# A change to a kernel

A Trainium2 kernel in Tile. Each change is traced through the code before it is run; then its result is given, and at the end why.

## The inputs

From the reference program:

~~~python
D_MODEL = 1024
BATCH = 1
SEQ = 256
DEPTH = 1
MEM_LEN = 256
CHUNK = 128
SG_GROUPS = 8
SG_GROUP_DIM = 64
SG_WIDTH = SG_GROUPS * SG_GROUP_DIM
MLA_HEADS = 8
MLA_NOPE = 64
MLA_ROPE = 32
MLA_V = 64
MLA_QK = MLA_NOPE + MLA_ROPE
MLA_Q_RANK = 384
MLA_KV_RANK = 256
MLA_WIDTH = MLA_HEADS * MLA_V
MEM_HEADS = 4
MEM_HEAD_DIM = 128
MEM_WIDTH = MEM_HEADS * MEM_HEAD_DIM
N_BRANCH = 3
D_FF = 2816
ROPE_BASE = 10000.0
EPS = 1e-6
Q_BLOCK = 128
NEG = -1e30
COL_U = 0
COL_V = COL_U + SG_WIDTH
COL_CQ = COL_V + SG_WIDTH
COL_CKV = COL_CQ + MLA_Q_RANK
COL_KR = COL_CKV + MLA_KV_RANK
COL_QM = COL_KR + MLA_ROPE
COL_GATE = COL_QM + MEM_WIDTH
IN_COLS = COL_GATE + N_BRANCH * D_MODEL
GRID_W = 64
CTX_LEN = 256
N_MIXERS = 2
CONV_WIDTH = 3
GLA_HEADS = 4
GLA_DK_TOT = D_MODEL // 2
GLA_DV_TOT = D_MODEL
GLA_DK = GLA_DK_TOT // GLA_HEADS
GLA_DV = GLA_DV_TOT // GLA_HEADS
GLA_GATE_RANK = 16
GLA_TAU = 16.0
GLA_CHUNK = 64
D_FF_2 = -(-8 * D_MODEL // (3 * 256)) * 256
N_ADA = 6
def setup_inputs(seed=0):
    out = dict(first_inputs(seed))
    for name, value in second_inputs(seed + 1).items():
        if name != "x":
            out[name + "_2"] = value
    return out
def setup_inputs(seed=0):
    import zlib
    import numpy as np
    out = dict(_drawn_inputs(seed))
    spreads = {}
    factors = {'b_gate': 8.0,
     'sg_ln_g': 28.644,
     'sg_ln_b': 64.0,
     'mla_cq_norm': 8.0,
     'mla_ckv_norm': 8.0,
     'mla_q_norm': 8.0,
     'mla_k_norm': 8.0,
     'mem_norm': 8.0,
     'mem_q_norm': 8.0,
     'mem_k_norm': 8.0,
     'ffn2_norm': 3.046,
     'ada_b_2': 3.959,
     'norm1_g_2': 5.463,
     'norm2_g_2': 64.0,
     'final_g_2': 7.825,
     'sg_b': 5.055}
    for name, (base, spread) in spreads.items():
        noise = np.random.default_rng([zlib.crc32(name.encode()), seed]).standard_normal(out[name].shape)
        drawn = base * np.exp(spread * noise) if base else spread * noise
        out[name] = __import__('jax').numpy.asarray(drawn.astype(out[name].dtype))
    for name, factor in factors.items():
        out[name] = (out[name] * factor).astype(out[name].dtype)
    return out
~~~

## The kernel

This version passes the check below. Parts that the changes do not touch are left out, as marked.

~~~python
from contextlib import ExitStack
import concourse.bass as bass
import concourse.tile as tile
from concourse import mybir
from concourse._compat import with_exitstack
from concourse.masks import make_identity
F32 = mybir.dt.float32
F32R = mybir.dt.float32r
I32 = mybir.dt.int32
AF = mybir.ActivationFunctionType
ALU = mybir.AluOpType
AX = mybir.AxisListType
PSUM = bass.MemoryType.PSUM
T = 256
D = 1024
KD = 8
FF = 2816
KF = 22
EPS = 1e-6
NEG = -1e30
H = 8
QK = 96
MH = 4
ROPE_INV = [
# ... lines 25 to 27 left out
TWO_PI_PARTS = (6.28125, 0.00193023681640625, 5.066394805908203e-06, 3.968374073792802e-09)
_ROUND = 12582912.0
WR = 5
WARM = (9, 8)
class Unit:
    def __init__(self, weights, pe, before=None, uses=()):
        self.weights, self.pe, self.before, self.uses = weights, pe, before, uses
        self.urgent = False
@with_exitstack
def block_kernel(ctx: ExitStack, tc: tile.TileContext, A: dict, out: bass.AP):
    nc = tc.nc
    act = nc.scalar.activation
    tt = nc.vector.tensor_tensor
    stt = nc.vector.scalar_tensor_tensor
# ... lines 42 to 44 left out
    ADD, SUB, MUL, MAX = ALU.add, ALU.subtract, ALU.mult, ALU.max
    ctx.enter_context(tc.manual_schedule())
    pers = ctx.enter_context(tc.tile_pool(name="pers", bufs=1))
    wp = ctx.enter_context(tc.tile_pool(name="wp", bufs=3))
    sm = ctx.enter_context(tc.tile_pool(name="sm", bufs=2))
    ps = ctx.enter_context(tc.tile_pool(name="ps", bufs=8, space=PSUM))
    def bank(shape):
        return ps.tile(shape, F32, tag="bank", name="bank")
    def small(n, tag, bufs=2):
        return sm.tile([128, n], F32, tag=tag, name=tag, bufs=bufs)
    M = (slice(0, 128), slice(128, 256))
    def wsrc(w, k0, k1, c0, c1):
        return w[128 * k0:128 * k1, c0:c1].rearrange("(k p) f -> p k f", p=128)
    class Weight:
        def __init__(self, src, a, b, gain=None):
            self.src, self.a, self.b, self.gain = src, a, b, gain
        def load(self):
            if self.src is None:
                return
            self.raw = wp.tile([128, self.a, self.b], F32, tag="raw", name="raw")
            nc.sync.dma_start(self.raw, self.src)
        def split(self):
# ... lines 67 to 69 left out
            self.hi = wp.tile([128, a, self.b], F32R, tag="whi", name="whi")
            self.lo = wp.tile([128, a, self.b], F32R, tag="wlo", name="wlo")
# ... lines 72 to 87 left out
    def mm3(o, sh, sl, mh, ml, start, stop):
        mm(o, sh, mh, start=start, stop=False)
        mm(o, sh, ml, start=False, stop=False)
        mm(o, sl, mh, start=False, stop=stop)
    def kouter(groups, mh, ml, n, ks=None):
        for k in (range(n) if ks is None else ks):
            for p, w, cs in groups:
                mm3(p, w.hi[:, k, cs], w.lo[:, k, cs], mh(k), ml(k), k == 0, k == n - 1)
    def tokmajor(p, sh, sl, w, t, k0, n, cs=slice(None)):
        s = slice(128 * t, 128 * t + 128)
        for k in range(k0, k0 + w.a):
            wh, wl = w.hi[:, k - k0, cs], w.lo[:, k - k0, cs]
            mm(p, sh(k)[:, s], wh, start=(k == 0), stop=False)
            mm(p, sh(k)[:, s], wl, start=False, stop=False)
            mm(p, sl(k)[:, s], wh, start=False, stop=(k == n - 1))
    sides = []
    state = {"split": 0, "load": 0, "real": 0}
    def side(g):
        sides.append(g)
        return g
    def wait(n):
        for _ in range(n):
            yield
    def step_sides():
        for g in list(sides):
            try:
                next(g)
            except StopIteration:
                sides.remove(g)
    def finish(g):
        for _ in g:
            pass
        if g in sides:
            sides.remove(g)
    def loads(n):
        while state["load"] < min(n, len(stream)):
            stream[state["load"]].load()
            state["load"] += 1
    def splits(limit):
        while state["split"] < len(stream):
            w = stream[state["split"]]
            real = isinstance(w, Weight)
            if real and state["real"] >= limit:
                return
            state["split"] += 1
            state["real"] += real
            yield from w.split()
            loads(state["split"] + 3)
    def plan(units):
        real = []
        for n, u in enumerate(units):
            stream.extend(u.weights)
            real.extend(w for w in u.weights if isinstance(w, Weight))
            for w in (*u.weights, *u.uses):
                w.until = n
            u.last = len(real)
        for n, u in enumerate(units):
            u.free = next((i for i, w in enumerate(real) if w.until > n), len(real))
    def run(units):
        for u in units:
            if u.before is not None:
                u.before()
            finish(splits(u.last))
            post = None
            gen = u.pe(*[w for w in u.weights if isinstance(w, Weight)])
            for r in gen:
                if r is not None:
                    post = r
                else:
                    step_sides()
            if u.urgent and post is not None:
                for _ in post:
                    pass
                post = None
            jobs = [j for j in (splits(u.free + 3), post) if j is not None]
            while jobs:
                for j in list(jobs):
# ... lines 165 to 169 left out
    ident = pers.tile([128, 128], F32, name="ident")
    make_identity(nc, ident)
    ones = pers.tile([128, 128], F32, name="ones")
    nc.vector.memset(ones, 1.0)
    warm = small(1, "warm", 1)
    act(warm, ones[:, 0:1], AF.Silu)
    def rsqrt(dst, ssum, n, scale):
        a, h, t = small(n, "rq_a"), small(n, "rq_h"), small(n, "rq_t")
        i = sm.tile([128, n], I32, tag="rq_i", name="rq_i")
        ts(a, ssum, scale, EPS, op0=MUL, op1=ADD)
        ts(i, a.bitcast(I32), 1, None, op0=ALU.arith_shift_right)
        ts(h, a, -0.5, None, op0=MUL)
        ts(dst.bitcast(I32), i, -1, 0x5F3759DF, op0=MUL, op1=ADD)
        for _ in range(3):
            tt(t, dst, dst, op=MUL)
            tt(t, t, h, op=MUL)
            stt(dst, t, 1.5, dst, op0=ADD, op1=MUL)
    xT = pers.tile([128, KD, T], F32, name="xT")
    NX = T + 2
    X = {}
    def xparts():
        X["h"] = pers.tile([128, KD, NX], F32R, tag="xhi", name="xhi")
        X["l"] = pers.tile([128, KD, NX], F32R, tag="xlo", name="xlo")
    def parts_of(h, l, n=T):
        return (lambda k: h[:, k, 0:n]), (lambda k: l[:, k, 0:n])
    def feed(rows):
        for k, g in rows:
            act(X["h"][:, k, 0:T], xT[:, k, :], AF.Copy, scale=g)
        yield
        for k, g in rows:
            stt(X["l"][:, k, 0:T], xT[:, k, :], g, X["h"][:, k, 0:T].bitcast(F32), op0=MUL, op1=SUB)
        for k, g in rows:
            if k == 0:
                X["sq"] = sm.tile([128, T], F32, tag="sqacc", name="sqacc")
                act(X["sq"], xT[:, k, :], AF.Square)
            else:
                sq = sm.tile([128, T], F32, tag="sq", name="sq")
# ... lines 207 to 209 left out
    def norm_col():
        pc = bank([128, 2])
        for t in range(2):
            mm(pc[:, t:t + 1], X["sq"][:, 128 * t:128 * t + 128], ones[:, 0:1], start=True, stop=True)
        rc = small(2, "rcol")
        rsqrt(rc, pc, 2, 1.0 / D)
        X["rc"] = rc
        X["rw"] = []
        for t in range(2):
            rw = sm.tile([128, 128], F32, tag="rw", name="rw")
            ts(rw, ones, rc[:, t:t + 1], None, op0=MUL)
            X["rw"].append(rw)
    def norm_row(half=False):
        pb = bank([128, T])
        for t in range(2):
            mm(pb[:, 128 * t:128 * t + 128], X["rw"][t], ident, start=True, stop=True)
        X["rb"] = sm.tile([128, T], F32, tag="rb", name="rb", bufs=1)
        act(X["rb"], pb, AF.Copy)
        if half:
            X["rh"] = sm.tile([128, T], F32, tag="rh", name="rh", bufs=1)
            act(X["rh"], pb, AF.Copy, scale=0.5)
    def bc2(ap, n=2):
        return ap.unsqueeze(1).to_broadcast([128, n, T])
    prow = pers.tile([128, 128], F32, name="prow")
    prow2 = pers.tile([40, 128], F32, name="prow2")
    pcol = pers.tile([128, 128], F32, name="pcol")
    pcol2 = pers.tile([128, 40], F32, name="pcol2")
    silc = pers.tile([128, 8], F32, name="silc")
    COL = {}
    at = 0
    VECS = (("mix_norm", 8), ("mem_norm", 8), ("ffn2_norm", 8), ("norm1_g_2", 8), ("norm2_g_2", 8),
# ... lines 241 to 245 left out
    NROW = at
    def load_params():
        for name, n in VECS:
            src = A[name]
            if name == "sg_b":
                src = src[0]
            elif name == "conv_w_2":
                src = src[0].rearrange("t (n p) -> (t n) p", p=128)
            else:
                src = src[0].rearrange("(n p) -> n p", p=128)
            nc.gpsimd.dma_start(prow[COL[name]:COL[name] + n, :], src)
        nc.gpsimd.dma_start(prow2, A["ada_b_2"][0, 0:5120].rearrange("(n p) -> n p", p=128))
    def params():
        pt = bank([128, NROW])
        nc.tensor.transpose(pt, prow[:NROW, :], ident[:NROW, :NROW])
        nc.vector.tensor_copy(pcol[:, 0:NROW], pt)
        pt = bank([128, 40])
        nc.tensor.transpose(pt, prow2, ident[:40, :40])
        nc.vector.tensor_copy(pcol2, pt)
        act(silc, pcol[:, COL["c_2"]:COL["c_2"] + 8], AF.Silu)
    def col(name, i=0):
        return pcol[:, COL[name] + i:COL[name] + i + 1]
    adac = pers.tile([128, 40], F32, name="adac")
    ACC = {}
    class Ada:
        def __init__(self, c, k2):
            self.c, self.k2 = c, k2
        def load(self):
            self.raw = wp.tile([128, 2, 1024], F32, tag="raw", name="araw")
            nc.sync.dma_start(self.raw, wsrc(A["ada_w_2"][0], 2 * self.k2, 2 * self.k2 + 2,
                                             1024 * self.c, 1024 * self.c + 1024))
        def split(self):
            for j in range(2):
                k = 2 * self.k2 + j
                if k == 0:
                    if "done" in ACC:
                        finish(ACC["done"])
                    ACC["a"] = sm.tile([128, 1024], F32, tag="adacc", name="adacc", bufs=1)
# ... lines 284 to 289 left out
        def done(self, acc):
            yield from wait(8)
            if self.c < 5:
                part = small(8, "adp")
# ... lines 294 to 306 left out
    g1p = pers.tile([128, 8], F32, name="g1p")
    g2p = pers.tile([128, 8], F32, name="g2p")
    stage = {}
    def open_pool(name, bufs):
        stage[name] = tc.tile_pool(name=name, bufs=bufs)
        return stage[name].__enter__()
    def close_pool(*names):
        for name in names:
            stage.pop(name).__exit__(None, None, None)
    H_ = {}
    def swiglu_post(pg, pu, i, n):
        rr = bc2(X["rb"], n)
        gr = H_["tmp"].tile([128, 2, T], F32, tag="gr", name="gr")[:, 0:n, :]
        tt(gr, pg, rr, op=MUL)
        act(gr, gr, AF.Silu)
        yield
        tt(gr, gr, pu, op=MUL)
        hh, hl = H_["hh"][:, i:i + n, :], H_["hl"][:, i:i + n, :]
        act(hh, gr, AF.Copy)
        yield
        tt(hl, gr, hh.bitcast(F32), op=SUB)
    def open_hid(n):
        def f():
            H_["tmp"] = open_pool("tmp" + n, 2)
            hid = H_["pool"] = open_pool("hid" + n, 1)
            H_["hh"] = hid.tile([128, KF, T], F32R, name="hh")
            H_["hl"] = hid.tile([128, KF, T], F32R, name="hl")
        return f
    def ffn_up_units(w, n, first=None):
        us = []
        banks = {}
        def wt(j):
            return [Weight(wsrc(w, 0, 8, c0 + 256 * j, c0 + 256 * j + 256), 8, 256) for c0 in (0, FF)]
        def pe0(*ws):
            b = [[bank([128, T]) for m in range(2)] for _ in ws]
            banks[0] = b
            kouter([(b[q][m], ws[q], M[m]) for q in range(2) for m in range(2)], *parts_of(X["h"], X["l"]), KD)
            yield
        def post0(pg, pu):
            norm_row(True)
            for m in range(2):
                yield from swiglu_post(banks[0][0][m].unsqueeze(1), banks[0][1][m].unsqueeze(1), m, 1)
            yield from swiglu_post(pg, pu, 2, 2)
        def pe(j, q):
            def f(wt_):
                p = bank([128, 2, T])
                banks[j, q] = p
                for m in range(2):
                    kouter([(p[:, m, :], wt_, M[m])], *parts_of(X["h"], X["l"]), KD)
                    if m == 0:
                        yield
                if j == 1 and q == 0:
                    norm_col()
                elif q == 1:
                    pg = banks.pop((j, 0))
                    yield post0(pg, p) if j == 1 else swiglu_post(pg, p, 2 * j, 2)
            return f
        us.append(first(banks) if first else Unit(wt(0), pe0, before=open_hid(n)))
# ... lines 365 to 368 left out
    def ffn_down_units(w, gain, before=None):
        us = []
        banks = {}
        def pe(mp, k0, k1):
            def f(wt_):
                if k0 == 0:
                    banks[mp] = [bank([128, T]) for _ in range(2)]
                hh, hl = H_["hh"], H_["hl"]
                for m in range(2):
                    for k in range(k0, k1):
                        mm3(banks[mp][m], wt_.hi[:, k - k0, M[m]], wt_.lo[:, k - k0, M[m]],
                            hh[:, k, :], hl[:, k, :], k == 0, k == KF - 1)
                    if m == 0:
                        yield
                if k1 == KF:
                    yield post(mp)
            return f
        def post(mp):
            for m in range(2):
                i = 2 * mp + m
                y = H_["tmp"].tile([128, T], F32, tag="y", name="y")
                tt(y, banks[mp][m], X["rh"], op=MUL)
                tt(xT[:, i, :], xT[:, i, :], y, op=ADD)
            yield from feed([(i, gain(i)) for i in (2 * mp, 2 * mp + 1)])
# ... lines 393 to 397 left out
    mkT = pers.tile([128, MH, T], F32, name="mkT")
    mv = pers.tile([128, 2, 512], F32, name="mv")
    MEM = {}
    class MemRows:
        def load(self):
            MEM["raw"] = wp.tile([128, 2, D], F32, tag="raw", name="m_tm")
            nc.sync.dma_start(MEM["raw"], A["mem"][0].rearrange("(t p) f -> p t f", p=128))
        def split(self):
            MEM["side"] = side(mem_prep())
            yield
    def mem_prep():
        for _ in range(4):
            yield
        mp = open_pool("memp", 1)
        raw = MEM["raw"]
        mh = mp.tile([128, KD, T], F32R, name="mh")
        ml = mp.tile([128, KD, T], F32R, name="ml")
        MEM["h"], MEM["l"] = mh, ml
        sh = small(4, "msh", 1)
        for q in range(4):
# ... lines 418 to 426 left out
            junk = H_["tmp"].tile([128, 512], F32, tag="gr", name="junk")
# ... lines 428 to 435 left out
    def mem_units():
        us = []
        w = A["mem_w_kv"][0]
        banks = {}
        def pe(c, k0):
            def f(wt_):
                if k0 == 0:
                    if c == 0:
                        finish(MEM["side"])
                    banks[c] = [bank([128, 512]) for _ in range(2)]
                for t in range(2):
                    tokmajor(banks[c][t], lambda k: MEM["h"][:, k, :], lambda k: MEM["l"][:, k, :], wt_, t, k0, KD)
                    if t == 0:
                        yield
                if k0 == 4:
                    yield post(c)
            return f
        def post(c):
            rm = MEM["r"]
            if c == 1:
                for t in range(2):
                    act(mv[:, t, :], banks[1][t], AF.Copy, scale=rm[:, t:t + 1])
                    yield
                close_pool("memp")
                return
            hs, hr = small(8, "hs"), small(8, "hr")
            for t in range(2):
                sq = H_["tmp"].tile([128, MH, 128], F32, tag="gr", name="sqk")
                act(sq.rearrange("p h d -> p (h d)"), banks[0][t], AF.Square, scale=rm[:, t:t + 1])
                nc.vector.tensor_reduce(hs[:, 4 * t:4 * t + 4], sq, axis=AX.X, op=ADD)
                yield
            rsqrt(hr, hs, 8, 1.0 / 128)
            kn = []
            for t in range(2):
                ts(hr[:, 4 * t:4 * t + 4], hr[:, 4 * t:4 * t + 4], rm[:, t:t + 1], None, op0=MUL)
                z = H_["tmp"].tile([128, MH, 128], F32, tag="gr", name="kn")
                tt(z, banks[0][t].rearrange("p (h d) -> p h d", d=128),
                   hr[:, 4 * t:4 * t + 4].unsqueeze(2).to_broadcast([128, MH, 128]), op=MUL)
                kn.append(z)
                yield
            side(kT_side(kn))
        def kT_side(kn):
            yield from wait(7)
            for t in range(2):
                px = bank([128, MH, 128])
                for h in range(MH):
                    nc.tensor.transpose(px[:, h, :], kn[t][:, h, :], ident)
                act(mkT[:, :, 128 * t:128 * t + 128], px, AF.Copy, scale=col("mem_k_norm"))
# ... lines 484 to 487 left out
    MC = {}
    def mix_consts():
        yield
        pos_i = pers.tile([128, 2], I32, name="pos_i")
        nc.gpsimd.dma_start(pos_i, A["positions"].rearrange("o (t p) -> p (o t)", p=128))
        inv = pers.tile([128, 16], F32, name="inv")
        for j in range(16):
            nc.gpsimd.memset(inv[:, j:j + 1], ROPE_INV[j])
        for n, key in (("mla_q_norm", "qg"), ("mla_k_norm", "kg")):
            MC[key] = pers.tile([128, QK], F32, name=key)
            nc.gpsimd.dma_start(MC[key], A[n][0:1, :].to_broadcast([128, QK]))
        mask = MC["mask"] = pers.tile([128, T], F32, name="mask")
# ... lines 500 to 516 left out
        sin = MC["sin"] = pers.tile([128, 2, 16], F32, name="sin")
        cos = MC["cos"] = pers.tile([128, 2, 16], F32, name="cos")
        act(sin, ang, AF.Sin)
        act(cos, ang, AF.Sin, scale=0.5)
        tt(cos, cos, cos, op=MUL)
        ts(cos, cos, -2.0, 1.0, op0=MUL, op1=ADD)
    def mix_units():
        us = []
        win = A["w_in"][0]
        B = {}
        G = {}
        def w3(shape, dt=F32, name="w3"):
            return B["mx"].tile(shape, dt, tag="w3", name=name, bufs=8)
        def w2(shape, name="w2"):
            return B["mx"].tile(shape, F32, tag="w2", name=name, bufs=6)
        def y4(shape, dt=F32R, name="y4"):
            return B["mx"].tile(shape, dt, tag="y4", name=name, bufs=4)
        def begin():
            B["mx"] = open_pool("mx", 1)
        def zunit(key, c0, c1, k0, post=None, before=None, mid=None, after=None):
            def f(wt_):
                if k0 == 0:
                    B[key] = [bank([128, c1 - c0]) for _ in range(2)]
                hi, lo = parts_of(X["h"], X["l"])
                for t in range(2):
                    tokmajor(B[key][t], hi, lo, wt_, t, k0, KD)
                    if t == 0:
                        yield
                        if mid:
                            mid()
                if after:
                    after()
                if post:
                    yield post()
            us.append(Unit([Weight(wsrc(win, k0, k0 + 4, c0, c1), 4, c1 - c0)], f, before=before))
        def lr_post():
# ... lines 553 to 555 left out
            kr = B["kr"] = B["mx"].tile([128, 2, 32], F32, name="kr")
# ... lines 557 to 574 left out
        def lr_T():
            yield from wait(4)
            z = B["lrz"]
            for q, (key, n) in enumerate((("cq", 3), ("ck", 2))):
# ... lines 579 to 588 left out
        def headchain(zs, g, key, after=()):
            hs, hr = small(16, "hs16"), small(16, "hr16")
            for t in range(2):
                sq = w3([128, H, QK], name="sq")
                ptt(sq, zs[t], zs[t], op=MUL)
                yield from wait(2)
                nc.vector.tensor_reduce(hs[:, 8 * t:8 * t + 8], sq, axis=AX.X, op=ADD)
            yield
            rsqrt(hr, hs, 16, 1.0 / QK)
            dst = B[key] = B["mx"].tile([QK, H, T], F32, name=key)
# ... lines 599 to 604 left out
            for t in range(2):
# ... lines 606 to 615 left out
                tt(x2, r[:, 2], r[:, 3], op=ADD)
                yield from wait(WR)
                for hp in range(2):
                    px = bank([QK, 4, 128])
# ... lines 620 to 623 left out
        def uq_pe(w0, w1):
            ws = (w0, w1)
            B["uq"] = {}
            for t in range(2):
                for c in range(2):
                    p = B["uq"][t, c] = bank([128, 4, QK])
                    tokmajor(p.rearrange("p h d -> p (h d)"), lambda k: B["cqh"][:, k, :], lambda k: B["cql"][:, k, :],
                             ws[c], t, 0, 3)
                yield
            yield uq_post()
        def uq_post():
            zs = []
            for t in range(2):
                z = w3([128, H, QK], name="qz")
                for c in range(2):
                    act(z[:, 4 * c:4 * c + 4, :], B["uq"][t, c], AF.Copy)
                zs.append(z)
                yield
            B["qside"] = side(headchain(zs, MC["qg"], "qT"))
        def ukv_pe(w):
            B["ukv"] = {}
            for t in range(2):
                for c in range(2):
                    p = B["ukv"][t, c] = bank([128, 4, 128])
                    tokmajor(p.rearrange("p h d -> p (h d)"), lambda k: B["ckh"][:, k, :], lambda k: B["ckl"][:, k, :],
                             w, t, 0, 2, slice(512 * c, 512 * c + 512))
                yield
            yield ukv_post()
        def ukv_post():
            zs = []
            vb = B["vb"] = B["mx"].tile([128, 2, H, 64], F32, name="vb")
# ... lines 655 to 681 left out
        def mq_T(zs):
            yield from wait(4)
            mqT = B["mqT"] = B["mx"].tile([128, MH, T], F32, name="mqT")
            for t in range(2):
                px = bank([128, MH, 128])
                for h in range(MH):
                    nc.tensor.transpose(px[:, h, :], zs[t][:, h, :], ident)
                act(mqT[:, :, 128 * t:128 * t + 128], px, AF.Copy, scale=col("mem_q_norm"))
                yield
        def to_parts(y, yh, yl, t):
            px = bank([128, 4, 128])
            for j in range(4):
                nc.tensor.transpose(px[:, j, :], y[:, 128 * j:128 * j + 128], ident)
            s = slice(128 * t, 128 * t + 128)
            act(yh[:, :, s], px, AF.Copy)
            tt(yl[:, :, s], px, yh[:, :, s].bitcast(F32), op=SUB)
        def v_post():
            uv = B["uv"] = B["mx"].tile([128, 4, 512], F32, tag="m8", name="uv")
            for t in range(2):
                act(uv[:, 2 + t, :], B["v"][t], AF.Gelu, scale=X["rc"][:, t:t + 1])
                yield
            B["sg"] = side(sg_side())
        def u_post():
            for t in range(2):
                act(B["uv"][:, t, :], B["u"][t], AF.Gelu, scale=X["rc"][:, t:t + 1])
                yield
            B["udone"] = True
        def sg_side():
# ... lines 710 to 733 left out
            for t in range(2):
# ... lines 735 to 737 left out
                ptt(vt, vt, lnw[1], op=ADD)
            yield from wait(4)
            for q in range(2):
                px = bank([128, 4, 128])
# ... lines 742 to 758 left out
            for t in range(2):
                ptt(mts[t], mts[t], uv[:, t, :], op=MUL)
            yield from wait(3)
            for t in range(2):
                to_parts(mts[t], yh, yl, t)
                yield
        def gate_unit(b, mp, sig=()):
            def f(wt_):
                p = bank([128, 2, T])
                for m in range(2):
                    kouter([(p[:, m, :], wt_, M[m])], *parts_of(X["h"], X["l"]), KD)
                    if m == 0:
                        yield
                yield post(p)
            def post(p):
                g = G[b, mp] = w3([128, 2, T], name="gate")
                tt(g, p, bc2(X["rb"]), op=MUL)
                yield
                for bb in sig:
                    yield from sigmoids(bb)
            c0 = 2208 + 1024 * b + 256 * mp
            us.append(Unit([Weight(wsrc(win, 0, 8, c0, c0 + 256), 8, 256)], f))
        def sigmoids(b):
            for mp in range(4):
                for m in range(2):
                    act(G[b, mp][:, m, :], G[b, mp][:, m, :], AF.Sigmoid, bias=col("b_gate", 8 * b + 2 * mp + m))
                yield
        def branch_units(b, wname, ykey, need, post2=None, before=None):
            def pe(hf):
                def f(wt_):
                    yh, yl = B[ykey]
                    if hf == 0 and b == 0:
                        B["merged"] = B["mx"].tile([128, KD, T], F32, tag="m8", name="merged")
                    pp = []
                    for q in range(2):
                        p = bank([128, 2, T])
                        for m in range(2):
                            cs = slice(256 * q + 128 * m, 256 * q + 128 * m + 128)
                            kouter([(p[:, m, :], wt_, cs)], lambda k: yh[:, k, :], lambda k: yl[:, k, :], 4)
                        pp.append(p)
                        if q == 0:
                            yield
                    yield post(hf, pp)
                return f
            def post(hf, pp):
                for q in range(2):
                    mp = 2 * hf + q
                    md = B["merged"][:, 2 * mp:2 * mp + 2, :]
                    g = G.pop((b, mp))
                    if b == 0:
                        tt(md, pp[q], g, op=MUL)
                    else:
                        tt(g, pp[q], g, op=MUL)
                        (tt if post2 else ptt)(md, md, g, op=ADD)
                    yield
                    if post2:
                        post2(mp)
# ... lines 816 to 831 left out
        def softmax2(e):
            ef = e.rearrange("p h k -> p (h k)")
            px = bank([128, 4, 128])
            for j in range(4):
                nc.tensor.transpose(px[:, j, :], ef[:, 128 * j:128 * j + 128], ident)
            eT = w2([128, 4, 128], "eT")
            act(eT, px, AF.Copy)
            return eT
        def attention(lag=2):
# ... lines 841 to 846 left out
            E, ET, S, O = {}, {}, {}, {}
# ... lines 848 to 896 left out
        def start_attention():
            finish(B["mqside"])
            B["att"] = side(attention())
# ... lines 900 to 922 left out
        def pre_c():
            finish(B["att"])
# ... lines 925 to 927 left out
        def before_c():
            old()
            for b in (2, 1):
                for _ in sigmoids(b):
                    pass
        us[nb].before = before_c
        def merged_parts(mp):
            ks = slice(2 * mp, 2 * mp + 2)
            md = B["merged"][:, ks, :]
            h, l = w3([128, 2, T], F32R, "mh"), w3([128, 2, T], F32R, "ml")
            act(h, md, AF.Copy)
            tt(l, md, h.bitcast(F32), op=SUB)
            O_[mp] = (h, l)
        O_ = {}
        branch_units(1, "w_branch_b", "yb", (), merged_parts)
        def wo_pe(mps):
            def f(*ws):
                if mps[0] == 0:
                    xparts()
                b = [bank([128, T]) for _ in range(2 * len(mps))]
                hl = [(lambda k, i=i: O_[k // 2][i][:, k % 2, :]) for i in range(2)]
                gs = [(p, ws[m // 2], M[m % 2]) for m, p in enumerate(b)]
                if len(ws) > 1:
                    kouter(gs, *hl, KD)
                else:
                    for g in gs:
                        kouter([g], *hl, KD)
                        yield
                yield wo_post(mps[0], b)
            return f
        def wo_post(mp, b):
            for m in range(len(b)):
                i = 2 * mp + m
                tt(xT[:, i, :], xT[:, i, :], b[m], op=ADD)
                if m % 2:
                    yield from feed([(j, col("ffn2_norm", j)) for j in (i - 1, i)])
# ... lines 964 to 967 left out
    def shift_cols(s0):
        xh, xl = X["h"], X["l"]
        for p in (xh, xl):
            nc.vector.memset(p[:, :, T:NX].bitcast(F32), 0.0)
        sh = adac[:, s0:s0 + 8].unsqueeze(2)
        nc.vector.tensor_copy(xh[:, :, T:T + 1], sh)
        tt(xl[:, :, T:T + 1], sh, xh[:, :, T:T + 1].bitcast(F32), op=SUB)
    def conv_units():
        us = []
        B = {}
        w = A["conv_w_in_2"][0]
        cw = COL["conv_w_2"]
        loc = {}
        def banks_of(mp):
            for i in (2 * mp, 2 * mp + 1):
                loc[i] = [bank([128, NX]) for _ in range(3)]
        def tile_unit(mp, q, ms, w, row=False):
            def f(*_):
                if q == 0:
                    banks_of(mp)
                for m in ms:
                    kouter([(loc[2 * mp + m][q], w, M[m])], *parts_of(X["h"], X["l"], NX), KD)
                    if m != ms[-1]:
                        yield
                if row:
                    yield post0()
                elif q == 1:
                    yield conv_part(mp)
                elif q == 2 and mp > 0:
                    yield gate_part(2 * mp + ms[-1])
            return f
        def first(*ws):
            banks_of(0)
            kouter([(loc[m][q], ws[q], M[m]) for q in range(2) for m in range(2)], *parts_of(X["h"], X["l"], NX), KD)
            norm_col()
            yield
        def begin():
            B["tmp"] = open_pool("cvt", 2)
            cv = open_pool("cv", 1)
            B["yh"] = cv.tile([128, KD, T], F32R, name="cyh")
            B["yl"] = cv.tile([128, KD, T], F32R, name="cyl")
        C = {}
        def conv_part(mp):
            tmp, rb = B["tmp"], X["rb"]
            st = []
            for i in (2 * mp, 2 * mp + 1):
                p = loc[i]
                bb = tmp.tile([128, 2], F32, tag="bb", name="bb")
                for q in range(2):
                    act(bb[:, q:q + 1], p[q][:, T:T + 1], AF.Copy)
                t1 = tmp.tile([128, T], F32, tag="t1", name="t1")
                t2 = tmp.tile([128, T], F32, tag="t2", name="t2")
# ... lines 1020 to 1024 left out
            for i, bb, t1, t2 in st:
                cvv = C[i] = tmp.tile([128, 4, 64], F32, tag="cvv", name="cvv", bufs=3)
# ... lines 1027 to 1035 left out
        def gate_part(i):
            p = loc.pop(i)
            bb = B["tmp"].tile([128, 1], F32, tag="bg", name="bg")
            t3 = B["tmp"].tile([128, T], F32, tag="t3", name="t3")
            act(bb, p[2][:, T:T + 1], AF.Copy)
            tt(t3, p[2][:, 0:T], X["rb"], op=MUL)
            yield
            stt(t3, t3, bb, C.pop(i).rearrange("p r c -> p (r c)"), op0=ADD, op1=MUL)
            act(B["yh"][:, i, :], t3, AF.Copy)
            yield
            tt(B["yl"][:, i, :], t3, B["yh"][:, i, :].bitcast(F32), op=SUB)
        def post0():
            norm_row()
            yield from conv_part(0)
            yield from gate_part(0)
            yield from gate_part(1)
        for mp in range(4):
            ws = [Weight(wsrc(w, 0, 8, c0 + 256 * mp, c0 + 256 * mp + 256), 8, 256) for c0 in (1024, 2048, 0)]
            if mp == 0:
                us.append(Unit(ws[:2], first, before=begin))
            else:
                us.extend(Unit([ws[q]], tile_unit(mp, q, (0, 1), ws[q])) for q in range(2))
            us.append(Unit([ws[2]], tile_unit(mp, 2, (0,), ws[2])))
            us.append(Unit([], tile_unit(mp, 2, (1,), ws[2], mp == 0), uses=[ws[2]]))
        us[-1].urgent = us[-2].urgent = True
        def out_first(*ws):
            xparts()
            shift_cols(24)
            b = [bank([128, T]) for _ in range(4)]
            kouter([(b[m], ws[m // 2], M[m % 2]) for m in range(4)], *parts_of(B["yh"], B["yl"]), KD)
            yield out_post(b, 0)
        def out_pe(mp):
            def f(wt_):
                b = [bank([128, T]) for _ in range(2)]
                for m in range(2):
                    kouter([(b[m], wt_, M[m])], *parts_of(B["yh"], B["yl"]), KD)
                    if m == 0:
                        yield
                yield out_post(b, 2 * mp)
            return f
        def out_post(b, i0):
            for m, p in enumerate(b):
                i = i0 + m
                stt(xT[:, i, :], p, adac[:, 16 + i:17 + i], xT[:, i, :], op0=MUL, op1=ADD)
                if m % 2:
                    yield from feed([(j, g2p[:, j:j + 1]) for j in (i - 1, i)])
        wo = [Weight(wsrc(A["conv_w_out_2"][0], 0, 8, 256 * mp, 256 * mp + 256), 8, 256) for mp in range(4)]
        us.append(Unit(wo[:2], out_first))
        for mp in (2, 3):
            us.append(Unit([wo[mp]], out_pe(mp)))
        return us
    F3 = {}
    def last_units():
        us = []
        w = A["ffn_w_in_2"][0]
        loc = {}
        def begin():
            F3["tmp"] = open_pool("tmp3", 2)
            hid = open_pool("hid3", 1)
            for n, sh, dt in (("hh", [128, KF, T], F32R), ("hl", [128, KF, T], F32R), ("x4", [128, 2, D], F32),
                              ("fgb", [128, D], F32), ("g2b", [128, D], F32), ("part", [128, 2], F32),
                              ("root", [128, 2], F32)):
                F3[n] = hid.tile(sh, dt, name="f3" + n)
            ACC["g2b"] = F3["g2b"]
            nc.gpsimd.dma_start(F3["fgb"], A["final_g_2"].unsqueeze(0).to_broadcast([128, D]))
            nc.gpsimd.dma_start(F3["g2b"], A["ada_b_2"][0:1, 5120:6144].to_broadcast([128, D]))
        def post(i):
            pg, pu = loc.pop(i)
            tmp, rb = F3["tmp"], X["rb"]
            bb = tmp.tile([128, 2], F32, tag="bb", name="bb")
            act(bb[:, 0:1], pg[:, T:T + 1], AF.Copy)
            act(bb[:, 1:2], pu[:, T:T + 1], AF.Copy)
            gr = tmp.tile([128, T], F32, tag="gr", name="gr")
            ur = tmp.tile([128, T], F32, tag="ur", name="ur")
            tt(gr, pg[:, 0:T], rb, op=MUL)
            act(gr, gr, AF.Silu, bias=bb[:, 0:1])
            tt(ur, pu[:, 0:T], rb, op=MUL)
            yield
            stt(gr, ur, bb[:, 1:2], gr, op0=ADD, op1=MUL)
            hh, hl = F3["hh"][:, i, :], F3["hl"][:, i, :]
            act(hh, gr, AF.Copy)
            yield
            tt(hl, gr, hh.bitcast(F32), op=SUB)
        def first(*ws):
            b = [[bank([128, NX]) for _ in range(2)] for m in range(2)]
            loc[0], loc[1] = b
            kouter([(b[m][q], ws[q], M[m]) for m in range(2) for q in range(2)], *parts_of(X["h"], X["l"], NX), KD)
            norm_col()
            yield
        def tile_unit(i, q, wq):
            def f(*_):
                if q == 0:
                    loc[i] = [bank([128, NX]) for _ in range(2)]
                kouter([(loc[i][q], wq, M[i % 2])], *parts_of(X["h"], X["l"], NX), KD)
                if i == 2 and q == 1:
                    yield post0()
                elif q == 1:
                    yield post(i)
            return f
        def post0():
            norm_row()
            yield from post(0)
            yield from post(1)
            yield from post(2)
        for j in range(KF // 2):
            ws = [Weight(wsrc(w, 0, 8, c0 + 256 * j, c0 + 256 * j + 256), 8, 256) for c0 in (0, FF)]
            if j == 0:
                us.append(Unit(ws, first, before=begin))
                continue
            for m in range(2):
                for q in range(2):
                    us.append(Unit([ws[q]] if m == 0 else [], tile_unit(2 * j + m, q, ws[q]), uses=[ws[q]]))
        def x4_side():
            for q in range(4):
                yield
                t, hf = q // 2, q % 2
                px = bank([128, 4, 128])
                for n in range(4):
                    nc.tensor.transpose(px[:, n, :], xT[:, 4 * hf + n, 128 * t:128 * t + 128], ident)
                act(F3["x4"][:, t, 512 * hf:512 * hf + 512], px.rearrange("p a b -> p (a b)"), AF.Copy)
                yield
        us[12].before = lambda: side(x4_side())
        wd = A["ffn_w_out_2"][0]
        pd = {}
        CH = ((0, 512), (512, 768), (768, 1024))
        ss = small(6, "fss", 1).rearrange("p (t c) -> p t c", c=3)
        def down(ci, k0, k1):
            def f(wt_):
                c0, c1 = CH[ci]
                if k0 == 0:
                    pd[ci] = [bank([128, c1 - c0]) for _ in range(2)]
                for t in range(2):
                    tokmajor(pd[ci][t], lambda k: F3["hh"][:, k, :], lambda k: F3["hl"][:, k, :], wt_, t, k0, KF)
                    if t == 0:
                        yield
                if k1 == KF:
                    yield dpost(ci)
            return f
        def down_last(t, ws):
            def f(*_):
                c0, c1 = CH[-1]
                if ws[0][0] == 0:
                    pd[t, 2] = bank([128, c1 - c0])
                for k0, w in ws:
                    tokmajor(pd[t, 2], lambda k: F3["hh"][:, k, :], lambda k: F3["hl"][:, k, :], w, t, k0, KF)
                    yield
                if ws[-1][0] + ws[-1][1].a == KF:
                    yield finale(t)
            return f
        def dpost_t(p, t, ci):
            c0, c1 = CH[ci]
            xs = F3["x4"][:, t, c0:c1]
            y = F3["tmp"].tile([128, 512], F32, tag="yf", name="yf")[:, 0:c1 - c0]
            tt(y, p, F3["g2b"][:, c0:c1], op=MUL)
            tt(xs, xs, y, op=ADD)
            act(y, xs, AF.Square, accum_out=ss[:, t, ci:ci + 1])
            tt(xs, xs, F3["fgb"][:, c0:c1], op=MUL)
        def dpost(ci):
            for t in range(2):
                dpost_t(pd[ci][t], t, ci)
                yield
            if ci == 1:
                tt(F3["part"], ss[:, :, 0], ss[:, :, 1], op=ADD)
                ts(F3["part"], F3["part"], 1.0 / D, EPS, op0=MUL, op1=ADD)
                act(F3["root"], F3["part"], AF.Sqrt)
        def finale(t):
            part, root = F3["part"][:, t:t + 1], F3["root"][:, t:t + 1]
            dpost_t(pd[t, 2], t, 2)
            s = ss[:, t, 2:3]
            act(root, s, AF.Sqrt, scale=1.0 / D, bias=part)
            v, y = small(1, "fv"), small(1, "fy")
            ts(v, s, 1.0 / D, part, op0=MUL, op1=ADD)
            nc.vector.reciprocal(y, root)
            stt(v, y, v, y, op0=MUL, op1=MUL)
            ts(v, v, -0.5, 1.5, op0=MUL, op1=ADD)
            tt(y, y, v, op=MUL)
            for c0, c1, q in ((0, 320, nc.scalar), (320, 672, nc.sync), (672, 1024, nc.sync)):
                xs = F3["x4"][:, t, c0:c1]
                if q is nc.scalar:
                    act(xs, xs, AF.Copy, scale=y)
                else:
                    ts(xs, xs, y, None, op0=MUL)
                q.dma_start(out[0, 128 * t:128 * t + 128, c0:c1], xs)
# ... lines 1219 to 1229 left out
    frow = pers.tile([8, 128], F32, name="frow")
    fcol = pers.tile([128, 8], F32, name="fcol")
    def first_unit(banks):
        w = A["ffn1_w_gu"][0]
        ws = [Weight(None, 8, 256) for _ in range(2)]
        def before():
            open_hid("1")()
            xin = open_pool("xin", 1)
            x_tm = xin.tile([128, 2, D], F32, name="x_tm")
            xparts()
            for wt_ in ws:
                wt_.raw = wp.tile([128, 8, 256], F32, tag="raw", name="raw")
                wt_.hi = wp.tile([128, 8, 256], F32R, tag="whi", name="whi")
                wt_.lo = wp.tile([128, 8, 256], F32R, tag="wlo", name="wlo")
# ... lines 1244 to 1254 left out
            wu = xin.tile([128, T], F32R, name="wu")
            nc.vector.memset(wu.bitcast(F32), 0.0)
            pw = bank([128, T])
            def keep_warm(n):
                for _ in range(n):
                    mm(pw, wu[:, 0:128], wu, start=True, stop=True)
# ... lines 1261 to 1265 left out
            def tr(q):
                for j in range(2):
                    k = 2 * q + j
                    px[k] = bank([128, T])
                    for t in range(2):
                        nc.tensor.transpose(px[k][:, 128 * t:128 * t + 128], x_tm[:, t, 128 * k:128 * k + 128], ident)
# ... lines 1272 to 1275 left out
            def part(q, i):
                ks = slice(2 * q, 2 * q + 2)
                act(ws[i].hi[:, ks, :], ws[i].raw[:, ks, :], AF.Copy)
                tt(ws[i].lo[:, ks, :], ws[i].raw[:, ks, :], ws[i].hi[:, ks, :].bitcast(F32), op=SUB)
            def xpart(q):
                for j in range(2):
                    k = 2 * q + j
                    xh = X["h"][:, k, 0:T]
                    act(xh, px[k], AF.Copy, scale=fcol[:, k:k + 1])
                    stt(X["l"][:, k, 0:T], px[k], fcol[:, k:k + 1], xh.bitcast(F32), op0=MUL, op1=SUB)
            def squares(q):
                for k in (2 * q, 2 * q + 1):
                    act(xT[:, k, :], px[k], AF.Copy)
                    if k == 0:
                        sq = X["sq"] = sm.tile([128, T], F32, tag="sqacc", name="sqacc")
                    else:
                        sq = sm.tile([128, T], F32, tag="sq", name="sq")
                    ptt(sq, xT[:, k, :], xT[:, k, :], op=MUL)
                    if k > 0:
                        ptt(X["sq"], X["sq"], sq, op=ADD)
            for q in range(4):
# ... lines 1297 to 1300 left out
                for i in range(2):
                    if i == 1:
                        part(q, 1)
                        squares(q)
                    kouter([(b[i][m], ws[i], M[m]) for m in range(2)], *parts_of(X["h"], X["l"]), KD,
                           (2 * q, 2 * q + 1))
            close_pool("xin")
            load_params()
        def pe(*_):
            yield
        return Unit(ws, pe, before=before)
    up1 = ffn_up_units(A["ffn1_w_gu"][0], "1", first_unit)
    mem = mem_units()
    dn1 = ffn_down_units(A["ffn1_w_down"][0], lambda i: col("mix_norm", i), before=xparts)
    mix = mix_units()
    up2 = ffn_up_units(A["ffn2_w_gu"][0], "2")
    dn2 = ffn_down_units(A["ffn2_w_down"][0], lambda i: g1p[:, i:i + 1])
    cnv = conv_units()
    fin = last_units()
    up1[5].before = lambda: (params(), side(mix_consts()))
    up1[-6].weights.append(MemRows())
    slots = [up1[n] for n in (9, 11, 13, 15, 20)] + [mem[1], mem[3], dn1[1]] + dn1[5::2]
    slots += up2[2:9:2] + up2[13:20:2]
    for n, u in enumerate(slots):
        u.weights.append(Ada(n // 4, n % 4))
    for k2 in range(4):
        fin[4 * k2 + 8].weights.append(Ada(5, k2))
    def dn2_begin():
        xparts()
        stt(g1p, adac[:, 8:16], 1.0, pcol[:, COL["norm1_g_2"]:COL["norm1_g_2"] + 8], op0=ADD, op1=MUL)
        shift_cols(0)
    dn2[0].before = dn2_begin
    mix_begin = mix[0].before
    mix[0].before = lambda: (close_pool("hid1", "tmp1"), mix_begin())
    up2_begin = up2[0].before
    def to_up2():
        close_pool("mx")
        up2_begin()
    up2[0].before = to_up2
    cnv_begin = cnv[0].before
    cnv[0].before = lambda: (close_pool("hid2", "tmp2"), cnv_begin())
    cout = cnv[-3].pe
    def g2p_first(*ws):
        stt(g2p, adac[:, 32:40], 1.0, pcol[:, COL["norm2_g_2"]:COL["norm2_g_2"] + 8], op0=ADD, op1=MUL)
        yield from cout(*ws)
    cnv[-3].pe = g2p_first
    fin_begin = fin[0].before
    fin[0].before = lambda: (close_pool("cv", "cvt"), fin_begin())
    units = up1 + mem + dn1 + mix + up2 + dn2 + cnv + fin
    for stage_units in (up1, dn1, mix, up2, dn2, cnv):
        stage_units[-1].urgent = True
# ... lines 1352 to 1354 left out
_INS = [
# ... lines 1356 to 1362 left out
def kernel(**inputs):
    import numpy as _np
    import concourse.bacc as _bacc
    import concourse.tile as _tile
    from concourse import mybir as _mybir
    from concourse.bass_utils import run_bass_kernel_spmd as _run
    nc = _bacc.Bacc("TRN2", target_bir_lowering=False, num_devices=1)
    arrays, aps = {}, {}
    for name in _INS:
        a = _np.ascontiguousarray(inputs[name])
        arrays["in_" + name] = a
        aps[name] = nc.dram_tensor("in_" + name, a.shape, _mybir.dt.from_np(a.dtype), kind="ExternalInput").ap()
    out = nc.dram_tensor("out_0", (1, T, D), F32, kind="ExternalOutput").ap()
# ... lines 1376 to 1380 left out
~~~

## The check

Each version is built for the chip and then run in the instruction-level simulator with its race detector on. The run must end, and the outputs must be finite and agree with the reference within bounds. A version can fail by a data race, a semaphore race, a deadlock, NaN or inf, wrong values, a read of memory that it has not written, or a refusal by the build. The simulator fills memory that was never written with NaN and refuses most reads of bytes that still belong to an earlier tile. Tile gives a tile its slot at its first write; tiles of one tag take their slots in the order in which the code first writes them, while other ready work may be reordered; a deadlock over slots is found when the kernel is built. The race detector takes semaphore waits and drains, with what follows from them, as order. Queue order serves between TensorE's matmuls and transposes, except in the row-tile case below; on another engine it does not order a compute instruction's write after an earlier compute instruction's read, whatever the distance. It also counts as data races, when nothing orders them, two engines on one PSUM bank and 32-partition quadrant, reads included; two matmuls from different row tiles of one tiling mode into one bank and quadrant; and two Pool instructions in which different Q7 cores both read or both write the same 16 partitions, the cores being counted from each operand's start partition. A wait on an engine's compute instruction covers its earlier compute instructions. Most reads of SBUF or PSUM bytes last written under another tensor's name are refused, padding included.

## Change 1, to the kernel above

~~~diff
--- before.py
+++ after.py
@@ -181,8 +181,13 @@
         ts(h, a, -0.5, None, op0=MUL)
         ts(dst.bitcast(I32), i, -1, 0x5F3759DF, op0=MUL, op1=ADD)
         for _ in range(3):
-            tt(t, dst, dst, op=MUL)
-            tt(t, t, h, op=MUL)
+            if n <= 2:
+                for c in range(n):
+                    cs = slice(c, c + 1)
+                    stt(t[:, cs], dst[:, cs], h[:, cs], dst[:, cs], op0=MUL, op1=MUL)
+            else:
+                tt(t, dst, dst, op=MUL)
+                tt(t, t, h, op=MUL)
             stt(dst, t, 1.5, dst, op0=ADD, op1=MUL)
     xT = pers.tile([128, KD, T], F32, name="xT")
     NX = T + 2
@@ -1099,52 +1104,63 @@
             ACC["g2b"] = F3["g2b"]
             nc.gpsimd.dma_start(F3["fgb"], A["final_g_2"].unsqueeze(0).to_broadcast([128, D]))
             nc.gpsimd.dma_start(F3["g2b"], A["ada_b_2"][0:1, 5120:6144].to_broadcast([128, D]))
-        def post(i):
-            pg, pu = loc.pop(i)
-            tmp, rb = F3["tmp"], X["rb"]
-            bb = tmp.tile([128, 2], F32, tag="bb", name="bb")
-            act(bb[:, 0:1], pg[:, T:T + 1], AF.Copy)
-            act(bb[:, 1:2], pu[:, T:T + 1], AF.Copy)
-            gr = tmp.tile([128, T], F32, tag="gr", name="gr")
-            ur = tmp.tile([128, T], F32, tag="ur", name="ur")
-            tt(gr, pg[:, 0:T], rb, op=MUL)
-            act(gr, gr, AF.Silu, bias=bb[:, 0:1])
-            tt(ur, pu[:, 0:T], rb, op=MUL)
-            yield
-            stt(gr, ur, bb[:, 1:2], gr, op0=ADD, op1=MUL)
-            hh, hl = F3["hh"][:, i, :], F3["hl"][:, i, :]
-            act(hh, gr, AF.Copy)
-            yield
-            tt(hl, gr, hh.bitcast(F32), op=SUB)
+        G3 = {}
+        def gate_part(j):
+            for i in (2 * j, 2 * j + 1):
+                pg = loc[i][0]
+                bb = F3["tmp"].tile([128, 1], F32, tag="bb", name="bb")
+                act(bb, pg[:, T:T + 1], AF.Copy)
+                gr = G3[i] = F3["tmp"].tile([128, T], F32, tag="gr", name="gr", bufs=4)
+                tt(gr, pg[:, 0:T], X["rb"], op=MUL)
+                act(gr, gr, AF.Silu, bias=bb)
+            yield
+        def up_part(j):
+            st = []
+            for i in (2 * j, 2 * j + 1):
+                pu = loc.pop(i)[1]
+                bb = F3["tmp"].tile([128, 1], F32, tag="bu", name="bu")
+                act(bb, pu[:, T:T + 1], AF.Copy)
+                ur = F3["tmp"].tile([128, T], F32, tag="ur", name="ur")
+                tt(ur, pu[:, 0:T], X["rb"], op=MUL)
+                st.append((i, bb, ur, G3.pop(i)))
+            yield
+            for i, bb, ur, gr in st:
+                stt(gr, ur, bb, gr, op0=ADD, op1=MUL)
+                act(F3["hh"][:, i, :], gr, AF.Copy)
+            yield
+            for i, bb, ur, gr in st:
+                tt(F3["hl"][:, i, :], gr, F3["hh"][:, i, :].bitcast(F32), op=SUB)
         def first(*ws):
             b = [[bank([128, NX]) for _ in range(2)] for m in range(2)]
             loc[0], loc[1] = b
             kouter([(b[m][q], ws[q], M[m]) for m in range(2) for q in range(2)], *parts_of(X["h"], X["l"], NX), KD)
             norm_col()
             yield
-        def tile_unit(i, q, wq):
-            def f(*_):
-                if q == 0:
-                    loc[i] = [bank([128, NX]) for _ in range(2)]
-                kouter([(loc[i][q], wq, M[i % 2])], *parts_of(X["h"], X["l"], NX), KD)
-                if i == 2 and q == 1:
+        def tile_unit(j, q):
+            def f(wt_):
+                for m in range(2):
+                    if q == 0:
+                        loc[2 * j + m] = [None, None]
+                    p = loc[2 * j + m][q] = bank([128, NX])
+                    kouter([(p, wt_, M[m])], *parts_of(X["h"], X["l"], NX), KD)
+                    if m == 0:
+                        yield
+                if j == 1 and q == 0:
+                    norm_row()
                     yield post0()
-                elif q == 1:
-                    yield post(i)
+                else:
+                    yield up_part(j) if q == 1 else gate_part(j)
             return f
         def post0():
-            norm_row()
-            yield from post(0)
-            yield from post(1)
-            yield from post(2)
+            yield from gate_part(0)
+            yield from up_part(0)
+            yield from gate_part(1)
         for j in range(KF // 2):
             ws = [Weight(wsrc(w, 0, 8, c0 + 256 * j, c0 + 256 * j + 256), 8, 256) for c0 in (0, FF)]
             if j == 0:
                 us.append(Unit(ws, first, before=begin))
-                continue
-            for m in range(2):
-                for q in range(2):
-                    us.append(Unit([ws[q]] if m == 0 else [], tile_unit(2 * j + m, q, ws[q]), uses=[ws[q]]))
+            else:
+                us.extend(Unit([ws[q]], tile_unit(j, q)) for q in range(2))
         def x4_side():
             for q in range(4):
                 yield
@@ -1154,7 +1170,7 @@
                     nc.tensor.transpose(px[:, n, :], xT[:, 4 * hf + n, 128 * t:128 * t + 128], ident)
                 act(F3["x4"][:, t, 512 * hf:512 * hf + 512], px.rearrange("p a b -> p (a b)"), AF.Copy)
                 yield
-        us[12].before = lambda: side(x4_side())
+        us[6].before = lambda: side(x4_side())
         wd = A["ffn_w_out_2"][0]
         pd = {}
         CH = ((0, 512), (512, 768), (768, 1024))
@@ -1324,7 +1340,7 @@
     for n, u in enumerate(slots):
         u.weights.append(Ada(n // 4, n % 4))
     for k2 in range(4):
-        fin[4 * k2 + 8].weights.append(Ada(5, k2))
+        fin[3 * k2 + 4].weights.append(Ada(5, k2))
     def dn2_begin():
         xparts()
         stt(g1p, adac[:, 8:16], 1.0, pcol[:, COL["norm1_g_2"]:COL["norm1_g_2"] + 8], op0=ADD, op1=MUL)
~~~

### Trace

1. The hunks, in order.
- `rsqrt`: for n <= 2, one `stt` per column on `t`, `dst`, `h` replaces two `tt`.
- `post` splits into `gate_part` and `up_part`. Tags in `tmp3`: `bb` [128,1], new `bu` [128,1], `gr` now `bufs=4`, `ur` 2 slots.
- `tile_unit(j, q)`: two `bank` tiles per unit; `norm_row()` moves into the pe of (1,0); `post0` reordered.
- Unit list: 1 + 20 up units in place of 1 + 40.
- `x4_side` moves from `us[12]` to `us[6]`; it uses `bank` and `x4`.
- `Ada(5, k2)` moves to `fin[4]`, `[7]`, `[10]`, `[13]`; tags `raw`, `adacc`.

2. Is the new `rsqrt` the same arithmetic? The call gives `(dst*h)*dst` against the old `(dst*dst)*h`; only the rounding differs. The scalar `h[:, cs]` is [128,1] fp32 in SBUF, and all operands start at partition 0. `h` is written by `ts(h, a, -0.5, ...)` before the loop. With n = 2, c = 0 and 1 write both columns of `t` before `stt(dst, t, 1.5, dst, ...)` reads them. The neighbours are VectorE instructions on the same tiles, outside any critical section, so Tile adds the waits. Further callers may sit in omitted lines (`mem_prep`, `lr_post`, `sg_side`); the loop over `range(n)` covers any n <= 2.

3. Do the split parts compute the old `post`? Gate: `gr = Silu(pg*rb + bb)`. Up: `(ur + bu) * gr`, then `hh` and `hl`. Column T = 256 of the [128,258] bank is written by `kouter` over NX columns, with start at k == 0. Each bank holds one group of 1032 bytes. Weight `ws[q]` with `M[m]` gives hidden tile 2j+m, as the old `M[i % 2]` did. j = 10 writes tiles 20 and 21, the last of KF = 22.

4. Is the Python bookkeeping sound? `run` starts a post only after the pe generator ends. Unit (1,0) sets `loc[2]`, `loc[3]`; `post0` pops `loc[0]`, `loc[1]` and `G3[0]`, `G3[1]`, and fills `G3[2]`, `G3[3]`. Unit (1,1) fills `loc[2][1]`, `loc[3][1]`, and `up_part(1)` pops them. The body of `while jobs` is left out; its condition runs until no job remains. `X["rb"]` is read inside the parts after `norm_row()` has set it, so it is the new tile.

5. Can the 8 bank slots run out around `post0`? `first` writes four banks plus `pc`, and `pc` is released by the first `ts` in `rsqrt`. Unit (1,0) takes two banks and `norm_row` takes `pb`: 4 + 1 + 2 + 1 = 8 at most, and `pb` is the tile every held bank waits for. The passing order was four banks, `pc`, two for `loc[2]`, `pb`: also eight. The release lags of the preceding `out_post` banks depend on no later TensorE work. Unit (1,1) then needs two banks, freed by `gate_part(0)` readers traced earlier. No cycle forms.

6. Steady state with `x4_side`. Index 2j-1+q makes `us[6]` unit (3,1). Each new unit has one bare `yield`, so one `step_sides()` from the pe loop; whether the omitted job lines step sides too cannot be determined. With one step per unit, the eight yields put transposes in units 7, 9, 11 and 13, and the generator ends in unit 14. The first down unit is index 21, so `x4` is fully written before `dpost_t` reads it. Live banks: two gate, two up, one `px`, each released by readers traced right after. ScalarE and VectorE both read `pg` and `pu`. The Trainium skill, "PSUM — Partial Sum Buffer", states that two engines on one bank and quadrant collide, reads included. Each pair lies within one tile, and Tile's bank tracker serializes such a pair.

7. Slots of `tmp3`. `gr` with 4 slots: `post0` allocates tiles 0,1, then 2,3, which fills four. `gate_part(2)` takes tiles 4,5 on the slots of 0,1, whose last reader `tt(hl)` was traced in `up_part(0)`. At j = 10, tiles 20,21 reuse those of 16,17. `ur` and `bu`: two live per `up_part`, two slots, released by the `stt` of the same part. `bb`: two per `gate_part`, released by the Silu in the same trip. Each wait points backwards in trace order.

8. Weight slots `whi`/`wlo`, 3 each. `splits(u.free + 3)` keeps at most three weights unfinished beyond unit n. Each new weight has `until` equal to its own unit, so after unit n the slots are n+1..n+3, and the slot reused belongs to a weight whose matmuls are already traced. After `fin[0]` (two weights, `free` past both) two new weights split onto slots freed by units up to 0. The counting holds.

9. Is `Ada(5, 0)` split too early? Its `done` for c = 5 is in omitted lines; `begin` sets `ACC["g2b"]` and loads `g2b`. `splits` continues past non-real entries until the next real weight exceeds the limit. `Ada(5,0)` follows the weight of `fin[4]` in the stream. Real weights of `fin`, from r: r, r+1 (unit 0), r+2 (unit 1), ..., r+5 (unit 4). After unit n >= 1, `free` = r+n+2 and the limit is r+n+5. Weight r+5 needs a limit of r+6, so n = 1: the split is traced after `fin[1]`, well after `begin`. Its load, three entries ahead, only touches `raw`, whose slots free in stream order.

10. Is `Ada(5, 3)` complete in time? It follows the weight of `fin[13]` and is split after `fin[10]`. `done` begins with `wait(8)`. With one side step per unit, units 11 to 20 give ten steps, and the down units of chunk 0 add one each before `dpost(0)` reads `g2b`. The old units 1..40 had no bare `yield` at all, while the sides had to advance for the passing code to write `x4`; the omitted job lines therefore step sides as well, or the down units did. Either way the new arrangement gives at least ten steps plus those before the first `dpost`. The length of `done` after its wait is in omitted lines and is not guessed at.

11. Space. `gr` grows from 2 to 4 slots of 1024 bytes, +2048 bytes per partition; `bu` adds two small padded slots. `hid3` holds 22528*2 + 8192 + 4096*2 = 61440 bytes plus small tiles. The earlier `mx` stage uses the same region with 8 `w3`, 6 `w2`, 4 `y4` slots and more; its total cannot be formed from the printed lines. Growth is small, so the sum is skipped.

12. Weighing. No printed line yields a fault. The riskiest new access is `tt(gr, pg[:, 0:T], X["rb"], op=MUL)` in `gate_part(0)` with eight banks in use; `norm_row()` ahead of `yield post0()` writes `rb` first and needs only the eighth bank. Remaining doubts are the 2 KiB of SBUF growth and the timing of `done`. The forecast is a pass.

Verdict before the run: it passes the check (chance of passing: 82 in 100).

### Result

The version passed the check.

## Why change 1 passed

A near version deadlocked:

~~~text
DeadlockException: Deadlock detected!
Tile bank_8798 (needed by I-8799, InstMatmult from kernel.py::225) is waiting for a slot of tag 'bank' (without tag= or offset=, a tile's tag is its name) of pool 'ps' (bufs=8); all of that tag's slots are held by bank_8541, bank_8542, bank_8543, bank_8544, bank_8682, bank_8707, bank_8745, bank_8770.
Tile araw_8824 (needed by I-8825, InstDMACopy from kernel.py::275) is waiting for a slot of tag 'raw' of pool 'wp' (bufs=3); all of that tag's slots are held by raw_8680, raw_8738, raw_8743.
If the tiles on a line above must be live at the same time, raise bufs= for their tag or give some of them another tag.
[cut]
~~~

From that version to this one:

~~~diff
--- before.py
+++ after.py
@@ -182,6 +182,11 @@
         ts(dst.bitcast(I32), i, -1, 0x5F3759DF, op0=MUL, op1=ADD)
         for _ in range(3):
-            tt(t, dst, dst, op=MUL)
-            tt(t, t, h, op=MUL)
+            if n <= 2:
+                for c in range(n):
+                    cs = slice(c, c + 1)
+                    stt(t[:, cs], dst[:, cs], h[:, cs], dst[:, cs], op0=MUL, op1=MUL)
+            else:
+                tt(t, dst, dst, op=MUL)
+                tt(t, t, h, op=MUL)
             stt(dst, t, 1.5, dst, op0=ADD, op1=MUL)
     xT = pers.tile([128, KD, T], F32, name="xT")
@@ -1141,16 +1146,14 @@
                     if m == 0:
                         yield
-                if j == 1 and q == 1:
+                if j == 1 and q == 0:
+                    norm_row()
                     yield post0()
-                elif q == 1:
-                    yield up_part(j)
-                elif j > 1:
-                    yield gate_part(j)
+                else:
+                    yield up_part(j) if q == 1 else gate_part(j)
             return f
         def post0():
-            norm_row()
-            for j in range(2):
-                yield from gate_part(j)
-                yield from up_part(j)
+            yield from gate_part(0)
+            yield from up_part(0)
+            yield from gate_part(1)
         for j in range(KF // 2):
             ws = [Weight(wsrc(w, 0, 8, c0 + 256 * j, c0 + 256 * j + 256), 8, 256) for c0 in (0, FF)]
~~~

The tightest place is the `bank` tag (`ps`, `bufs=8`) at the start of `last_units`. Every gate and up bank is held until a reader multiplies it by `X["rb"]`, and `rb` comes from `pb = bank([128, T])` in `norm_row`. So `pb` must get a slot while those banks are held. The rule comes from the code and the message.

Here `if j == 1 and q == 0: norm_row()` writes `pb` after four banks of `first` and two of unit (1,0). Six banks wait on `rb`; `pc` is released by `rsqrt` independently. `pb` always finds a slot, and `gate_part(0)` and `up_part(0)` then free four banks before unit (1,1) needs two.

The near version had `if j == 1 and q == 1: yield post0()` with `norm_row()` inside `post0`, and no `gate_part` before it. By then 4 + 2 + 2 = 8 banks were written, all waiting on `rb`. The message shows this: `bank_8798`, needed by matmul I-8799, waits while `bank_8541` to `bank_8544` (likely the four of `first`) and `bank_8682`, `bank_8707`, `bank_8745`, `bank_8770` (likely units (1,0) and (1,1)) hold every slot. That matmul is the one into `pb`: line 225 of `kernel.py`, which the near version leaves in place, is the `mm(pb[...], ...)` in `norm_row`. The `araw_8824` wait on `raw` likely follows from the same stall. Tile found it while building, so no program existed.

On a chip. No chip run of this version is shown, and a pass in the simulator leaves that open.

The trace in hindsight. Step 5 decided it: 4 + 1 + 2 + 1 = 8, with `pb` the tile the gate and up banks wait for. Its phrase "every held bank" overreaches: `pc` waits only on `rsqrt`, so six wait on `pb`. Step 12 overcounts when it says that `norm_row()` needs "the eighth bank": the matmul into `pb` reads `rw`, which follows from the only reader of `pc`, so `pb` is the seventh live bank. Step 10 says "at least ten steps"; after the split following `fin[10]`, units 11 to 20 give at least ten, which holds, but the claim that the job lines or the down units stepped the sides was an inference about left-out lines. Steps 4, 6 and 10 rested on the left-out `while jobs` body and `done`; step 11 skipped the space sum. The result settles the 2048 bytes of `gr` growth and the timing of `done` in the simulator.

To carry over. When a change regroups matmul units that hold PSUM banks until a shared normalizer is ready, count the banks that are written before the tile that produces the normalizer and that wait on it. When the normalizer's tile takes its slot from the same tag, that count must stay below `bufs`.
